# A change to a kernel

A Trainium2 kernel in Tile for eight cores. Each change is traced through the code before it is run; then its result is given, and at the end why.

## The inputs

From the reference program:

~~~python
D_MODEL = 1024
BATCH = 1
SEQ = 512
DEPTH = 2
N_MIXERS = 2
EPS = 1e-6
BLOCK = 128
SWA_HEADS = 16
SWA_KV_HEADS = 2
SWA_HEAD_DIM = 64
WINDOW = 128
SWA_GROUP = SWA_HEADS // SWA_KV_HEADS
SWA_QKV_DIM = (SWA_HEADS + 2 * SWA_KV_HEADS) * SWA_HEAD_DIM
DIFF_HEADS = 8
DIFF_HEAD_DIM = 64
DIFF_QKV_DIM = 3 * DIFF_HEADS * 2 * DIFF_HEAD_DIM
D_FF = 2816
CONV_WIDTH = 3
N_A_LAYERS = (DEPTH + 1) // 2
N_B_LAYERS = DEPTH // 2
kernel_name = "hybrid_swa_sink_diffattn_alibi_convffn"
_drawn_inputs = setup_float32
def setup_float32(seed: int = 0) -> dict:
    key = jax.random.key(0)
    ks = jax.random.split(key, 24)
    f32 = jnp.float32
    def nrm(k, shape, scale):
        return jax.random.normal(k, shape, f32) * scale
    def gain(k, shape):
        return 1.0 + 0.02 * jax.random.normal(k, shape, f32)
    return {
        "x": jax.random.normal(ks[0], (BATCH, SEQ, D_MODEL), f32),
        "mix_pre_g": gain(ks[1], (DEPTH, D_MODEL)),
        "mix_post_g": gain(ks[2], (DEPTH, D_MODEL)),
        "ffn_pre_g": gain(ks[3], (DEPTH, D_MODEL)),
        "ffn_post_g": gain(ks[4], (DEPTH, D_MODEL)),
        "swa_w_qkv": nrm(ks[5], (N_A_LAYERS, D_MODEL, SWA_QKV_DIM), D_MODEL ** -0.5),
        "swa_sinks": nrm(ks[6], (N_A_LAYERS, SWA_HEADS), 1.0),
        "swa_w_o": nrm(ks[7], (N_A_LAYERS, SWA_HEADS * SWA_HEAD_DIM, D_MODEL),
                        (SWA_HEADS * SWA_HEAD_DIM) ** -0.5),
        "diff_w_qkv": nrm(ks[8], (N_B_LAYERS, D_MODEL, DIFF_QKV_DIM), D_MODEL ** -0.5),
        "diff_lam_q1": nrm(ks[9], (N_B_LAYERS, DIFF_HEAD_DIM), 0.1),
        "diff_lam_k1": nrm(ks[10], (N_B_LAYERS, DIFF_HEAD_DIM), 0.1),
        "diff_lam_q2": nrm(ks[11], (N_B_LAYERS, DIFF_HEAD_DIM), 0.1),
        "diff_lam_k2": nrm(ks[12], (N_B_LAYERS, DIFF_HEAD_DIM), 0.1),
        "diff_subln_g": gain(ks[13], (N_B_LAYERS, 2 * DIFF_HEAD_DIM)),
        "diff_w_o": nrm(ks[14], (N_B_LAYERS, DIFF_HEADS * 2 * DIFF_HEAD_DIM, D_MODEL),
                         (DIFF_HEADS * 2 * DIFF_HEAD_DIM) ** -0.5),
        "ffn_w_up": nrm(ks[15], (DEPTH, D_MODEL, 2 * D_FF), D_MODEL ** -0.5),
        "ffn_conv_w": nrm(ks[16], (DEPTH, CONV_WIDTH, 2 * D_FF), CONV_WIDTH ** -0.5),
        "ffn_conv_b": nrm(ks[17], (DEPTH, 2 * D_FF), 0.01),
        "ffn_w_down": nrm(ks[18], (DEPTH, D_FF, D_MODEL), D_FF ** -0.5),
    }
def setup_float32(seed=0):
    import zlib
    import numpy as np
    out = dict(_drawn_inputs(seed))
    spreads = {}
    factors = {'ffn_post_g': 3.284,
     'diff_lam_q1': 20.456,
     'diff_lam_k1': 49.253,
     'diff_subln_g': 40.024,
     'ffn_conv_b': 4.377,
     'diff_lam_q2': 8.0,
     'diff_lam_k2': 8.0}
    for name, (base, spread) in spreads.items():
        noise = np.random.default_rng([zlib.crc32(name.encode()), seed]).standard_normal(out[name].shape)
        drawn = base * np.exp(spread * noise) if base else spread * noise
        out[name] = __import__('jax').numpy.asarray(drawn.astype(out[name].dtype))
    for name, factor in factors.items():
        out[name] = (out[name] * factor).astype(out[name].dtype)
    return out
def setup_inputs():
    return {k: jnp.asarray(v).astype(jnp.bfloat16) for k, v in setup_float32(0).items()}
~~~

## The kernel

This version passes the check below. Parts that the changes do not touch are left out, as marked.

~~~python
import math
from concourse import bass, mybir
BF = mybir.dt.bfloat16
F32 = mybir.dt.float32
ALU = mybir.AluOpType
ACTF = mybir.ActivationFunctionType
GROUPS = [list(range(8))]
P = 128
KT = 8
EPS = 1e-6
LN_EXP = "natural_log_exp_and_others"
GELU = "gelu_apprx_tanh_and_others"
ARS = "abs_reciprocal_sqrt_and_small"
NEG = -1e30
CH = [(0, 128), (128, 128), (256, 96)]
def input_shard_spec():
    axes = ("core_a", "core_b", "hbm")
    return {
        "x": (None, axes, None),
        "swa_sinks": (None, axes),
        "ffn_w_down": (None, axes, None),
    }
def kernel(tc, ins, outs):
    nc = tc.nc
    lam_init = 0.8 - 0.6 * math.exp(-0.3)
    def order(after, before, sync=False):
        cls = mybir.DependencyClass.Sync if sync else mybir.DependencyClass.NoSync
        tc.add_manual_dep(
            after.ins,
            before.ins.name,
            mybir.DependencyInfo(cls, mybir.DependencyReason.DATA),
            reason="order",
        )
    act_state = {"load": None, "users": []}
    def act_set(name):
        ld = nc.scalar.preload_act_table_set(name)
        for u in act_state["users"]:
            order(ld, u)
        act_state["load"], act_state["users"] = ld, []
        return ld
    def act(out, in_, func, **kw):
        r = nc.scalar.activation(out, in_, func, **kw)
        if act_state["load"] is not None:
            order(r, act_state["load"])
        act_state["users"].append(r)
        return r
    with (
        tc.sbuf_pool(name="const", bufs=1) as cp,
        tc.sbuf_pool(name="wts", bufs=1) as wp,
        tc.sbuf_pool(name="work", bufs=2) as sp,
        tc.psum_pool(name="ps", bufs=7) as pp,
        tc.psum_pool(name="wm", bufs=1) as wmp,
        tc.manual_schedule(engines={mybir.EngineType.PE, mybir.EngineType.Activation, mybir.EngineType.DVE,
                                    mybir.EngineType.SP}),
    ):
        wz = cp.tile([P, 512], BF, name="wz")
        nc.vector.memset(wz[:], 0.0)
        wps = wmp.tile([P, 512], F32, name="wps")
        def warm(n, cols=512):
            for _ in range(n):
                nc.tensor.matmul(wps[:, 0:cols], lhsT=wz[:, 0:P], rhs=wz[:, 0:cols], start=True, stop=True)
        def psum(dtype=F32, cols=512):
            return pp.tile([P, cols], dtype, tag="ps", name="ps")
        x = ins["x"]
        xof = wp.tile([P, 512], BF, name="xof")
        nc.scalar.dma_start(out=xof[0:64, :], in_=x[0, :, 0:512])
        nc.sync.dma_start(out=xof[64:128, :], in_=x[0, :, 512:1024])
        xo = [xof[:, 0:256], xof[:, 256:512]]
        act_set(ARS)
        wqkv0 = ins["swa_w_qkv"][0].rearrange("(k p) c -> p k c", p=P)
        gr = cp.tile([P, P], BF, name="gr")
        nc.sync.dma_start(out=gr[0:16, :], in_=ins["mix_pre_g"].rearrange("l (k p) -> (l k) p", p=P))
        wkv = wp.tile([P, KT, 256], BF, name="wkv")
        nc.sync.dma_start(out=wkv[:], in_=wqkv0[:, :, 1024:1280])
        pid = nc.sync.partition_id()
        wq0 = wp.tile([P, KT, P], BF, name="wq0")
        nc.sync.dma_start(out=wq0[:], in_=wqkv0[:, :, bass.ds(pid * 128, 128)])
        sk = cp.tile([P, 2], BF, name="sk")
        nc.sync.dma_start(out=sk[:], in_=ins["swa_sinks"][0:1, :].broadcast_to([P, 2]))
        nc.sync.dma_start(out=gr[16:32, :], in_=ins["ffn_pre_g"].rearrange("l (k p) -> (l k) p", p=P))
        nc.sync.dma_start(out=gr[32:33, :], in_=ins["diff_subln_g"][:, :])
        def load_wo(name):
            t = wp.tile([P, KT, 1024], BF, name=name + "_t")
            src = ins[name][0].rearrange("(k p) c -> p k c", p=P)
            r = []
            for k in range(0, KT, 2):
                r.append(nc.sync.dma_start(out=t[:, k:k + 2, :], in_=src[:, k:k + 2, :]))
            return t, r
        def load_ffn(l):
            up = wp.tile([P, KT, 2, 352], BF, name=f"up{l}")
            src = ins["ffn_w_up"][l].rearrange("(k p) (h f) -> p k h f", p=P, h=2)
            r = []
            for k in range(0, KT, 2):
                for h in range(2):
                    r.append(nc.sync.dma_start(out=up[:, k:k + 2, h, :], in_=src[:, k:k + 2, h, bass.ds(pid * 352, 352)]))
            return up, r
        def load_dn(l):
            r = []
            dn = wp.tile([P, 3, 1024], BF, name=f"dn{l}")
            dsrc = ins["ffn_w_down"][l]
            r.append(nc.sync.dma_start(
                out=dn[:, 0:2, :], in_=dsrc[0:256, :].rearrange("(k p) c -> p k c", p=P)))
            r.append(nc.sync.dma_start(out=dn[0:96, 2, :], in_=dsrc[256:352, :]))
            return dn, r
        gpost = {(n, l): cp.tile([P, 512], BF, name=f"{n}{l}") for n in ("mix_post_g", "ffn_post_g") for l in range(2)}
        lamt = cp.tile([P, 4, 64], BF, name="lamt")
        cw = cp.tile([P, 704], BF, name="cw")
        cwv = cw[:].rearrange("p (h f) -> p h f", h=2)
        def small_loads():
            for j, n in enumerate(["diff_lam_q1", "diff_lam_k1", "diff_lam_q2", "diff_lam_k2"]):
                nc.sync.dma_start(out=lamt[:, j, :], in_=ins[n][0:1, :].broadcast_to([P, 64]))
            nc.sync.dma_start(
                out=cwv[0:6],
                in_=ins["ffn_conv_w"].rearrange("l t (h f) -> (l t) h f", h=2)[:, :, bass.ds(pid * 352, 352)],
            )
            nc.sync.dma_start(
                out=cwv[6:8],
                in_=ins["ffn_conv_b"].rearrange("l (h f) -> l h f", h=2)[:, :, bass.ds(pid * 352, 352)],
            )
            for (n, l), t in gpost.items():
                for j in range(2):
                    nc.sync.dma_start(out=t[64 * j:64 * j + 64, :],
                                      in_=ins[n][l:l + 1, j * 512:(j + 1) * 512].broadcast_to([64, 512]))
        vpid = nc.vector.partition_id()
        ones = cp.tile([P, P], F32, name="ones")
        nc.vector.memset(ones[:], 1.0)
        identf = cp.tile([P, P], F32, name="identf")
        nc.gpsimd.affine_select(out=identf[:], in_=ones[:], compare_op=ALU.is_equal, fill=0.0, base=0,
                                pattern=[[-1, P]], channel_multiplier=1)
        dist = cp.tile([P, 512], F32, name="dist")
        nc.gpsimd.iota(dist[:], pattern=[[-1, 512]], base=384, channel_multiplier=1,
                       allow_small_or_imprecise_dtypes=True)
        epst = cp.tile([P, 1], F32, name="epst")
        nc.vector.memset(epst[:], EPS)
        epso = cp.tile([P, 1], F32, name="epso")
        nc.vector.memset(epso[:], EPS * 2.0 ** -60)
        ident = cp.tile([P, P], BF, name="ident")
        nc.vector.tensor_copy(ident[:], identf[:])
        msk = cp.tile([P, P], F32, name="msk")
        nc.vector.tensor_copy(msk[:], identf[:])
        nc.vector.tensor_copy(msk[0:64, 64:128], identf[0:64, 0:64])
        nc.vector.tensor_copy(msk[64:128, 0:64], identf[64:128, 64:128])
        gT = cp.tile([P, 40], F32, name="gT")
        warm(7)
        slt = cp.tile([P, 24], F32, name="slt")
        slo = cp.tile([P, 3], F32, name="slo")
        bsw = cp.tile([P, 2, 256], F32, name="bsw")
        bdf = cp.tile([P, 512], F32, name="bdf")
        wk = wp.tile([P, KT, 64], BF, name="wk")
        wv = wp.tile([P, KT, 64], BF, name="wv")
        vkv = (vpid // 4) * 64
        sn0 = [[cp.tile([P, 257], F32, name=f"sn{h}{b}") for b in range(4)] for h in range(2)]
        negsk = cp.tile([P, 2], F32, name="negsk")
        def bias_consts():
            for h in range(16):
                nc.vector.memset(slt[:, h:h + 1], -(2.0 ** (-8.0 * (h + 1) / 16)))
            for h in range(8):
                nc.vector.memset(slt[:, 16 + h:17 + h], -(2.0 ** (-(h + 1))))
            nc.vector.tensor_copy(slo[:, 0:2], slt[:, bass.ds(vpid * 2, 2)])
            nc.vector.tensor_copy(slo[:, 2:3], slt[:, bass.ds(vpid + 16, 1)])
            for h in range(2):
                nc.vector.tensor_scalar(out=bsw[:, h, :], in0=dist[:, 256:512], scalar1=slo[:, h:h + 1], scalar2=None,
                                        op0=ALU.mult)
                nc.gpsimd.affine_select(out=bsw[:, h, :], in_=bsw[:, h, :], compare_op=ALU.is_ge, fill=NEG, base=128,
                                        pattern=[[-1, 256]], channel_multiplier=1)
                nc.gpsimd.affine_select(out=bsw[:, h, :], in_=bsw[:, h, :], compare_op=ALU.is_ge, fill=NEG, base=-1,
                                        pattern=[[1, 256]], channel_multiplier=-1)
            nc.vector.tensor_scalar(out=bdf[:], in0=dist[:], scalar1=slo[:, 2:3], scalar2=None, op0=ALU.mult)
            nc.gpsimd.affine_select(out=bdf[:], in_=bdf[:], compare_op=ALU.is_ge, fill=NEG, base=384,
                                    pattern=[[-1, 512]], channel_multiplier=1)
            nc.vector.tensor_scalar(out=negsk[:], in0=sk[:], scalar1=-1.0, scalar2=None, op0=ALU.mult)
            for h in range(2):
                for b in range(4):
                    nc.vector.tensor_copy(sn0[h][b][:, 256:257], negsk[:, h:h + 1])
        def rstd_of(cols, sps=None):
            if sps is None:
                sps = psum()
                for n, c in enumerate(cols):
                    nc.tensor.matmul(sps[:, 0:1], lhsT=msk[:], rhs=c, start=(n == 0), stop=(n == len(cols) - 1))
            rr = sp.tile([P, 2], F32, name="rr")
            act(rr[:, 1:2], sps[:, 0:1], ACTF.Abs_reciprocal_sqrt, scale=1.0 / 1024, bias=epst[:])
            return rr[:, 1:2]
        def ssq_dve(src, c):
            j = sp.tile([P, 256], F32, name="sqv")
            nc.vector.tensor_tensor_reduce(out=j[:], in0=src, in1=src, scale=1.0, scalar=0.0, op0=ALU.mult,
                                           op1=ALU.add, accum_out=c)
        def ssq_act(src, c):
            j = sp.tile([P, 512], BF, name="sqa")
            act(j[:, 0:src.shape[-1]], src, ACTF.Square, accum_out=c)
        H0, H1 = slice(0, 256), slice(256, 512)
        def add_norm(ps, res, g, mg, sq, sps=None):
            rs = rstd_of(sq, sps)
            xb = [sp.tile([P, 256], BF, name=f"xb{a}") for a in range(2)]
            for a, s in enumerate((H0, H1)):
                nc.vector.scalar_tensor_tensor(out=xb[a][:], in0=mg[:, s], scalar=rs, in1=res[:, s], op0=ALU.mult,
                                               op1=ALU.add)
            return [t[:] for t in xb], rs
        def full_res(mg, rs, res):
            xf = sp.tile([P, 512], F32, name="xf")
            nc.vector.scalar_tensor_tensor(out=xf[:], in0=mg[:], scalar=rs, in1=res[:], op0=ALU.mult, op1=ALU.add)
            return xf
        def pre_gather(xb, gcol, name, later, table, w0=5, w1=2, before_tr=None):
            warm(w0)
            sq = sp.tile([P, 2], F32, name="sqp")
            ssq_act(xb[0], sq[:, 0:1])
            ssq_dve(xb[1], sq[:, 1:2])
            rs = rstd_of([sq[:, 0:1], sq[:, 1:2]])
            dg = sp.tile([P, P], BF, name="dg")
            nc.vector.tensor_scalar(out=dg[:], in0=ident[:], scalar1=rs, scalar2=None, op0=ALU.mult)
            warm(w1)
            if before_tr is not None:
                before_tr()
            dst = [wp.tile([P, 8, P], BF, name=f"{name}{a}", tag=f"hall{a}", bufs=2) for a in range(4)]
            with tc.collective(replica_groups=GROUPS, shared_outs=[d[:] for d in dst], sems=4) as cc:
                incs = []
                for a in range(4):
                    hp = psum()
                    nc.tensor.matmul(hp[:, 0:P], lhsT=xb[a // 2][:, (a % 2) * P:(a % 2 + 1) * P], rhs=dg[:],
                                     start=True, stop=True)
                    h = sp.tile([P, P], BF, name=f"hs{a}")
                    gv = gT[:, gcol:gcol + 8].rearrange("p (j c) -> p c j", j=2)[:, a, :]
                    nc.vector.tensor_tensor(out=h[:].rearrange("p (j q) -> p j q", j=2),
                                            in0=hp[:, 0:P].rearrange("p (j q) -> p j q", j=2),
                                            in1=gv.unsqueeze(2).broadcast_to([P, 2, 64]), op=ALU.mult)
                    incs.append(cc.remote_dma_broadcast_einops(dst[a][:], h[:], remote_sem=cc.sems[a],
                                                               repeat="R p f -> S p R f"))
                act_set(table)
                warm(7)
                r = later()
                for a in range(4):
                    cc.wait_inc(cc.sems[a], incs[a], acquire=[dst[a][:]])
            views = [d[:].rearrange("p r (k f) -> p r k f", k=2) for d in dst]
            return [(lambda k=k: views[k // 2][:, :, k % 2, :]) for k in range(KT)], r
        def kb(k):
            return (k % 2) * 4 + k // 2
        lsum = cp.tile([P, 4], F32, name="lsum")
        neglam = cp.tile([P, 1], F32, name="neglam")
        def late_consts():
            ljunk = cp.tile([P, 64], F32, name="ljunk")
            for j in range(2):
                nc.vector.tensor_tensor_reduce(out=ljunk[:], in0=lamt[:, 2 * j, :], in1=lamt[:, 2 * j + 1, :],
                                               scale=1.0, scalar=0.0, op0=ALU.mult, op1=ALU.add,
                                               accum_out=lsum[:, j:j + 1])
            act(lsum[:, 2:4], lsum[:, 0:2], ACTF.Exp)
            nc.vector.tensor_tensor(out=neglam[:], in0=lsum[:, 3:4], in1=lsum[:, 2:3], op=ALU.subtract)
            nc.vector.tensor_scalar(out=neglam[:], in0=neglam[:], scalar1=-lam_init, scalar2=None, op0=ALU.add)
        kTs, v0s, qTs, pbs, PTs, ptp = [], [], [], {}, {}, {}
        oT = wp.tile([P, 8, 64], BF, name="oT0")
        lsum0 = cp.tile([P, 8], F32, name="lsum0")
        negm0 = cp.tile([P, 8], F32, name="negm0")
        ri0 = cp.tile([P, 8], F32, name="ri0")
        def l0_head():
            nc.vector.tensor_copy(wk[:], wkv[:, :, bass.ds(vkv, 64)])
            nc.vector.tensor_copy(wv[:], wkv[:, :, bass.ds(vkv + 128, 64)])
            bias_consts()
        def gains0():
            gp = psum(BF, 1024)
            nc.tensor.transpose(gp[:, 0:16], gr[0:16, :], ident[0:16, 0:16])
            nc.vector.tensor_copy(gT[:, 0:16], gp[:, 0:16])
        h0, _ = pre_gather(xo, 0, "hz", l0_head, LN_EXP, w0=0, w1=1, before_tr=gains0)
        kps, qps, vps = psum(), psum(), psum()
        gate = None
        for ks in (range(2), range(2, 4), range(4, 6), range(6, 8)):
            for k in ks:
                for e in range(2):
                    m = nc.tensor.matmul(kps[64 * e:64 * e + 64, :], lhsT=wk[:, kb(k), :], rhs=h0[k](), start=(k == 0),
                                         stop=(k == 7))
                    gate = gate or m
            for k in ks:
                nc.tensor.matmul(qps[:], lhsT=wq0[:, kb(k), :], rhs=h0[k](), start=(k == 0), stop=(k == 7))
        def v0_mm(i):
            for k in range(KT):
                for e in range(2):
                    nc.tensor.matmul(vps[64 * e:64 * e + 64, i * 64:(i + 1) * 64], lhsT=h0[k]()[:, 2 * i + e, :],
                                     rhs=wv[:, kb(k), :], start=(k == 0), stop=(k == KT - 1))
        wo0, ld = load_wo("swa_w_o")
        for d in ld:
            order(d, gate, sync=True)
        small_loads()
        kT = wp.tile([P, 512], BF, name="kT0")
        for hf in (H0, H1):
            nc.vector.tensor_copy(kT[:, hf], kps[:, hf])
        qT = wp.tile([P, 512], BF, name="qT0")
        for hf in (H0, H1):
            act(qT[:, hf], qps[:, hf], ACTF.Copy, scale=0.125)
        v0 = wp.tile([P, 4, 64], BF, name="v0")
        sps0 = {}
        def stage_s(b):
            w0 = max(0, b - 1) * P
            w = (b + 1) * P - w0
            for h in range(2):
                if b % 2 == 0:
                    sps0[b // 2, h] = psum()
                c = 0 if b == 0 else (P if b == 1 else (b % 2) * 256)
                dst = sps0[b // 2, h][:, c:c + w]
                nc.tensor.matmul(dst, lhsT=qT[64 * h:64 * h + 64, b * P:(b + 1) * P],
                                 rhs=kT[64 * h:64 * h + 64, w0:w0 + w], start=True, stop=True)
                sps0["v", b, h] = dst
        def stage_a(b):
            ktiles = [0] if b == 0 else [b - 1, b]
            o = 256 - len(ktiles) * P
            for h in range(2):
                sn = sn0[h][b]
                c = 2 * b + h
                nc.vector.tensor_tensor_reduce(out=sn[:, o:256], in0=sps0["v", b, h], in1=bsw[:, h, o:256],
                                               scale=-1.0, scalar=negsk[:, h:h + 1], op0=ALU.add, op1=ALU.min,
                                               accum_out=negm0[:, c:c + 1])
                pb = sp.tile([P, 257], BF, name=f"pb{h}", bufs=4)
                act(pb[:, o:257], sn[:, o:257], ACTF.Exp, scale=-1.0, bias=negm0[:, c:c + 1],
                    accum_out=lsum0[:, c:c + 1])
                pbs[b, h] = pb
        def stage_b(b):
            ktiles = [0] if b == 0 else [b - 1, b]
            nj = len(ktiles)
            o = 256 - nj * P
            nc.vector.reciprocal(ri0[:, 2 * b:2 * b + 2], lsum0[:, 2 * b:2 * b + 2])
            pts = []
            for h in range(2):
                pt = psum()
                dg = sp.tile([P, P], BF, name=f"dgs{h}")
                nc.vector.tensor_scalar(out=dg[:], in0=ident[:], scalar1=ri0[:, 2 * b + h:2 * b + h + 1], scalar2=None,
                                        op0=ALU.mult)
                for j in range(nj):
                    nc.tensor.matmul(pt[:, j * P:(j + 1) * P],
                                     lhsT=pbs[b, h][:, o + j * P:o + (j + 1) * P], rhs=dg[:], start=True, stop=True)
                pts.append(pt)
            ptp[b] = pts
        def stage_e(b, h):
            w = P if b == 0 else 256
            pts = ptp[b]
            if h == 0:
                PTs[b] = [sp.tile([P, 256], BF, name=f"PT{g}") for g in range(2)]
            if h == 0:
                act(PTs[b][0][:, 0:w], pts[0][:, 0:w], ACTF.Copy)
            else:
                nc.vector.tensor_copy(PTs[b][1][:, 0:w], pts[1][:, 0:w])
        def stage_c(b):
            ktiles = [0] if b == 0 else [b - 1, b]
            nj = len(ktiles)
            PT = PTs[b]
            ops = psum()
            for h in range(2):
                for j, kt in enumerate(ktiles):
                    nc.tensor.matmul(ops[64 * h:64 * h + 64, 0:P], lhsT=v0[:, kt, :],
                                     rhs=PT[h][:, j * P:(j + 1) * P],
                                     start=(j == 0), stop=(j == nj - 1))
            act(oT[:, 2 * b:2 * b + 2, :], ops[:, 0:P].rearrange("p (s f) -> p s f", s=2), ACTF.Copy)
        v0_mm(0)
        v0_mm(1)
        stage_s(0)
        stage_s(1)
        v0_mm(2)
        v0_mm(3)
        stage_s(2)
        stage_s(3)
        warm(4)
        stage_a(0)
        act(v0[:], vps[:, 0:256].rearrange("p (i d) -> p i d", i=4), ACTF.Copy)
        stage_a(1)
        stage_b(0)
        warm(2)
        stage_e(0, 0)
        stage_a(2)
        stage_e(0, 1)
        stage_b(1)
        stage_e(1, 0)
        stage_a(3)
        stage_c(0)
        warm(2)
        stage_e(1, 1)
        stage_b(2)
        stage_c(1)
        warm(2)
        stage_e(2, 0)
        stage_e(2, 1)
        stage_b(3)
        stage_c(2)
        warm(2)
        stage_e(3, 0)
        stage_e(3, 1)
        stage_c(3)
        late_consts()
        act_set(ARS)
        warm(3)
        def a2a(dst, src):
            with tc.collective(replica_groups=GROUPS, shared_outs=[dst[:]], sems=1) as cc:
                inc = cc.remote_dma_broadcast_einops(dst[:], src[:], remote_sem=cc.sems[0],
                                                     rearrange="R p S f -> S p R f")
                cc.wait_inc(cc.sems[0], inc, acquire=[dst[:]])
        oall0 = wp.tile([P, 8, 64], BF, name="oall0")
        a2a(oall0, oT)
        gp = psum(BF, 1024)
        nc.tensor.transpose(gp[:, 0:33], gr[0:33, :], ident[0:33, 0:33])
        nc.vector.tensor_copy(gT[:, 16:33], gp[:, 16:33])
        sublng = cp.tile([P, 1], F32, name="sublng")
        nc.vector.tensor_scalar(out=sublng[:], in0=gT[:, 32:33], scalar1=1.0 - lam_init, scalar2=None, op0=ALU.mult)
        cp_ps = psum(BF, 1024)
        for h in range(2):
            for m, (o, n) in enumerate(CH):
                nc.tensor.transpose(cp_ps[0:n, (h * 3 + m) * 8:(h * 3 + m) * 8 + 8],
                                    cwv[0:8, h, o:o + n], ident[0:8, 0:8])
        cT = cp.tile([P, 6, 8], F32, name="cT")
        for h in range(2):
# ... lines 404 to 406 left out
        warm(3)
        def oproj(wo, src):
            ps = psum()
            first = None
            for r in range(8):
                for j in range(2):
                    m = nc.tensor.matmul(ps[64 * j:64 * j + 64, :], lhsT=src[:, r, :],
                                         rhs=wo[:, r, j * 512:(j + 1) * 512], start=(r == 0), stop=(r == 7))
                    first = first or m
            return ps, first
        def ffn(l, h, up, dn, g):
            acts, first = [], []
            tiles = [(m, hf) for m in range(3) for hf in range(2)]
            ups = {}
            def up_mm(t, ks):
                m, hf = t
                o, n = CH[m]
                if t not in ups:
                    ups[t] = psum()
                for k in ks:
                    first.append(nc.tensor.matmul(ups[t][0:n, :], lhsT=up[:, kb(k), hf, o:o + n], rhs=h[k](),
                                                  start=(k == 0), stop=(k == KT - 1)))
            cs, gs = {}, {}
            def conv_i(t):
                m, hf = t
                n = CH[m][1]
                w = cT[0:n, hf * 3 + m, :]
                c = cs[t] = sp.tile([P, 512], BF, name=f"c{hf}")
                act(c[0:n, :], ups[t][0:n, :], ACTF.Identity, scale=w[:, 3 * l + 2:3 * l + 3], bias=w[:, 6 + l:7 + l])
            def conv_s(t):
                m, hf = t
                n = CH[m][1]
                u, c, w = ups[t], cs[t], cT[0:n, hf * 3 + m, :]
                nc.vector.scalar_tensor_tensor(out=c[0:n, 1:512], in0=u[0:n, 0:511], scalar=w[:, 3 * l + 1:3 * l + 2],
                                               in1=c[0:n, 1:512], op0=ALU.mult, op1=ALU.add)
                nc.vector.scalar_tensor_tensor(out=c[0:n, 2:512], in0=u[0:n, 0:510], scalar=w[:, 3 * l:3 * l + 1],
                                               in1=c[0:n, 2:512], op0=ALU.mult, op1=ALU.add)
            def gelu(m):
                n = CH[m][1]
                gs[m] = sp.tile([P, 512], BF, name="gl")
                act(gs[m][0:n, :], cs[m, 0][0:n, :], ACTF.Gelu_apprx_tanh)
            def mult(m):
                n = CH[m][1]
                a = wp.tile([P, 512], BF, name=f"act{m}_{l}", tag=f"act{m}", bufs=1)
                nc.vector.tensor_tensor(out=a[0:n, :], in0=gs[m][0:n, :], in1=cs[m, 1][0:n, :], op=ALU.mult)
                acts.append(a)
# ... lines 453 to 464 left out
            fsend = [wp.tile([P, 8, P], BF, name=f"fs{l}{a}", tag=f"fs{a}", bufs=1) for a in range(4)]
            recv = [wp.tile([P, 8, P], BF, name=f"rv{l}{a}", tag=f"rv{a}", bufs=1) for a in range(4)]
            mg = sp.tile([P, 512], F32, name="mg")
            sq = sp.tile([P, 4], F32, name="sq4")
# ... lines 469 to 502 left out
            def mask_mm(a):
                nc.tensor.matmul(sps[:, 0:1], lhsT=msk[:], rhs=sq[:, a:a + 1], start=(a == 0), stop=(a == 3))
            for a in range(4):
# ... lines 506 to 513 left out
                j = sp.tile([P, P], BF, name="sqs", bufs=4)
                act(j[:], fps[:, 0:P], ACTF.Square, accum_out=sq[:, a:a + 1])
                nc.vector.tensor_tensor(out=mg[:, s], in0=fps[:, 0:P], in1=g[:, s], op=ALU.mult)
            mask_mm(3)
            return mg, sps, first[0]
        def mix_tail(wo, oall, g, res, gcol, name):
            ps, first = oproj(wo, oall)
            sq = sp.tile([P, 2], F32, name="sq")
            mg = sp.tile([P, 512], F32, name="mg")
            ssq_act(ps[:], sq[:, 0:1])
            warm(3)
            nc.vector.tensor_tensor(out=mg[:], in0=ps[:], in1=g[:], op=ALU.mult)
            xb, rs = add_norm(ps, res, g, mg, [sq[:, 0:1]])
            h, xf = pre_gather(xb, gcol, name, lambda: full_res(mg, rs, res), GELU)
            return h, xf, first
        up0, ld_ffn0 = load_ffn(0)
        h1, x1, gate0 = mix_tail(wo0, oall0, gpost["mix_post_g", 0], xof, 16, "ha")
        for d in ld_ffn0:
            order(d, gate0, sync=True)
        dn0, late = load_dn(0)
        mg, sq, gate1 = ffn(0, h1, up0, dn0, gpost["ffn_post_g", 0])
        wqkv1 = ins["diff_w_qkv"][0].rearrange("(k p) c -> p k c", p=P)
        wq1 = wp.tile([P, KT, 384], BF, name="wq1")
        for j in range(3):
            late.append(nc.sync.dma_start(out=wq1[:, :, j * P:(j + 1) * P],
                                          in_=wqkv1[:, :, bass.ds(pid * 128 + j * 1024, 128)]))
        up1, r = load_ffn(1)
        late += r
        for d in late:
            order(d, gate1, sync=True)
        xb, rs = add_norm(None, x1, None, mg, None, sq)
        h2, x2 = pre_gather(xb, 8, "hb", lambda: full_res(mg, rs, x1), LN_EXP)
        qps, kpa, kpb = psum(), psum(), psum()
        spd = {(3, 0): psum(), (3, 1): psum()}
        vps = psum()
        gate2 = None
        for ks in (range(2), range(2, 4), range(4, 6), range(6, 8)):
            for k in ks:
                m = nc.tensor.matmul(qps[:], lhsT=wq1[:, kb(k), 0:P], rhs=h2[k](), start=(k == 0), stop=(k == 7))
                gate2 = gate2 or m
            for k in ks:
                for kp, r0 in ((kpa, 0), (kpb, 4)):
                    nc.tensor.matmul(kp[:, 0:256], lhsT=wq1[:, kb(k), P:2 * P], rhs=h2[k]()[:, r0:r0 + 4, :],
                                     start=(k == 0), stop=(k == 7))
        def v_mm(i):
            for k in range(KT):
                for e in range(2):
                    nc.tensor.matmul(vps[64 * e:64 * e + 64, i * P:(i + 1) * P], lhsT=h2[k]()[:, 2 * i + e, :],
                                     rhs=wq1[:, kb(k), 256:384], start=(k == 0), stop=(k == KT - 1))
        wo1, r = load_wo("diff_w_o")
        dn1, r1 = load_dn(1)
        for d in r + r1:
            order(d, gate2, sync=True)
        qT1 = wp.tile([P, 512], BF, name="qT1")
        act(qT1[:], qps[:], ACTF.Copy, scale=0.125)
        kT1 = wp.tile([P, 512], BF, name="kT1")
        act(kT1[:, H0], kpa[:, H0], ACTF.Copy)
        nc.vector.tensor_copy(kT1[:, H1], kpb[:, H0])
        v1 = wp.tile([P, 4, P], BF, name="v1")
        osb = wp.tile([P, 4, P], BF, name="osb")
        oss = wp.tile([P, 4], F32, name="oss")
        lsd = cp.tile([P, 8], F32, name="lsd")
        negmd = cp.tile([P, 8], F32, name="negmd")
        rid = cp.tile([P, 8], F32, name="rid")
        pds = {}
        def d_m(b):
            nk = (b + 1) * P
            for c in range(2):
                if 0 < b < 3:
                    spd[b, c] = psum()
                o = 256 if b == 0 else 0
                t = spd[max(b, 1), c][:, o:o + nk]
                spd["v", b, c] = t
                nc.tensor.matmul(t, lhsT=qT1[64 * c:64 * c + 64, b * P:(b + 1) * P],
                                 rhs=kT1[64 * c:64 * c + 64, 0:nk], start=True, stop=True)
        def d_a(b):
            nk = (b + 1) * P
            for c in range(2):
                z = 2 * b + c
                sn = sp.tile([P, 512], F32, name=f"sd{c}")
# ... lines 594 to 596 left out
                pb = sp.tile([P, 512], BF, name=f"pd{c}", bufs=3)
# ... lines 598 to 600 left out
        def d_b(b):
            nc.vector.reciprocal(rid[:, 2 * b:2 * b + 2], lsd[:, 2 * b:2 * b + 2])
            for c in range(2):
                dg = dgd[b, c] = sp.tile([P, P], BF, name=f"dgs{c}")
# ... lines 605 to 610 left out
        def d_p(b):
            pts = [psum() for _ in range(1 if b < 2 else 2)]
            for j in range(b + 1):
                pt = pts[j // 2][:, (j % 2) * P:(j % 2 + 1) * P]
                for c in range(2):
                    nc.tensor.matmul(pt, lhsT=pds[b, c][:, j * P:(j + 1) * P], rhs=dgd[b, c][:],
                                     start=(c == 0), stop=(c == 1))
            ptp[b] = pts
        def d_e(b):
            nk = (b + 1) * P
            pts = ptp[b]
            PTs[b] = [sp.tile([P, 256], BF, name=f"PT{h}") for h in range(2)]
            w = min(nk, 256)
            nc.vector.tensor_copy(PTs[b][0][:, 0:w], pts[0][:, 0:w])
            if b > 1:
                w = nk - 256
                nc.vector.tensor_copy(PTs[b][1][:, 0:w], pts[1][:, 0:w])
        ops1 = {}
        def d_o(b):
            PT = PTs[b]
            o1 = ops1[b] = psum()
            for j in range(b + 1):
                nc.tensor.matmul(o1[:, 0:P], lhsT=PT[j // 2][:, (j % 2) * P:(j % 2 + 1) * P], rhs=v1[:, j, :], start=(j == 0),
                                 stop=(j == b))
        def d_c(b):
            nc.vector.tensor_scalar(out=osb[:, b, :], in0=ops1[b][:, 0:P], scalar1=2.0 ** 66, scalar2=-(2.0 ** 66),
                                    op0=ALU.min, op1=ALU.max)
        def d_s(b):
            oj = sp.tile([P, P], BF, name="oj")
            act(oj[:], osb[:, b, :], ACTF.Square, scale=2.0 ** -40, accum_out=oss[:, b:b + 1])
        oT1 = wp.tile([P, 8, 64], BF, name="oT1")
        zs = cp.tile([P, 4], F32, name="zs")
        rso = cp.tile([P, 4], F32, name="rso")
        dgt = {}
        def d_z(bs, eng):
            eng.tensor_scalar(out=zs[:, bs], in0=oss[:, bs], scalar1=2.0 ** 48, scalar2=2.0 ** -30,
                              op0=ALU.is_lt, op1=ALU.mult)
        def d_r(bs):
            act(rso[:, bs], oss[:, bs], ACTF.Abs_reciprocal_sqrt, scale=2.0 ** 20 / 128, bias=epso[:])
        def d_g(b, eng):
            dgt[b] = sp.tile([P, P], BF, name=f"dgt{b}")
            eng.tensor_scalar(out=dgt[b][:], in0=ident[:], scalar1=rso[:, b:b + 1], scalar2=zs[:, b:b + 1],
                              op0=ALU.mult, op1=ALU.mult)
        def d_t(b, on_act):
            otp = psum()
            nc.tensor.matmul(otp[:, 0:P], lhsT=osb[:, b, :], rhs=dgt[b][:], start=True, stop=True)
            dst, src = oT1[:, 2 * b:2 * b + 2, :], otp[:, 0:P].rearrange("p (s f) -> p s f", s=2)
            if on_act:
                act(dst, src, ACTF.Copy, scale=sublng[:])
            else:
                nc.vector.tensor_scalar(out=dst, in0=src, scalar1=sublng[:], scalar2=None, op0=ALU.mult)
# ... lines 662 to 717 left out
        oall1 = wp.tile([P, 8, 64], BF, name="oall1")
        a2a(oall1, oT1)
        h3, x3, _ = mix_tail(wo1, oall1, gpost["mix_post_g", 1], x2, 24, "hc")
        mg, sq, _ = ffn(1, h3, up1, dn1, gpost["ffn_post_g", 1])
        xb, rs = add_norm(None, x3, None, mg, None, sq)
        fall = [wp.tile([P, 8, 256], BF, name=f"fall{a}") for a in range(2)]
# ... lines 724 to 734 left out
~~~

## The check

Each version is built for the chip and then run in the instruction-level simulator with its race detector on. The run must end, and the outputs must be finite and agree with the reference within bounds. A version can fail by a data race, a semaphore race, a deadlock, NaN or inf, wrong values, a read of memory that it has not written, or a refusal by the build. The simulator fills memory that was never written with NaN and refuses most reads of bytes that still belong to an earlier tile. Tile gives a tile its slot at its first write; tiles of one tag take their slots in the order in which the code first writes them, while other ready work may be reordered; a deadlock over slots is found when the kernel is built.

## Change 1, to the kernel above

~~~diff
--- before.py
+++ after.py
@@ -16,34 +16,22 @@
 def input_shard_spec():
     axes = ("core_a", "core_b", "hbm")
     return {
-        "x": (None, axes, None),
         "swa_sinks": (None, axes),
         "ffn_w_down": (None, axes, None),
     }
 def kernel(tc, ins, outs):
     nc = tc.nc
     lam_init = 0.8 - 0.6 * math.exp(-0.3)
-    def order(after, before, sync=False):
-        cls = mybir.DependencyClass.Sync if sync else mybir.DependencyClass.NoSync
+    def order(after, before):
         tc.add_manual_dep(
             after.ins,
             before.ins.name,
-            mybir.DependencyInfo(cls, mybir.DependencyReason.DATA),
+            mybir.DependencyInfo(mybir.DependencyClass.Sync, mybir.DependencyReason.DATA),
             reason="order",
         )
-    act_state = {"load": None, "users": []}
     def act_set(name):
-        ld = nc.scalar.preload_act_table_set(name)
-        for u in act_state["users"]:
-            order(ld, u)
-        act_state["load"], act_state["users"] = ld, []
-        return ld
-    def act(out, in_, func, **kw):
-        r = nc.scalar.activation(out, in_, func, **kw)
-        if act_state["load"] is not None:
-            order(r, act_state["load"])
-        act_state["users"].append(r)
-        return r
+        nc.scalar.preload_act_table_set(name)
+    act = nc.scalar.activation
     with (
         tc.sbuf_pool(name="const", bufs=1) as cp,
         tc.sbuf_pool(name="wts", bufs=1) as wp,
@@ -51,7 +39,7 @@
         tc.psum_pool(name="ps", bufs=7) as pp,
         tc.psum_pool(name="wm", bufs=1) as wmp,
         tc.manual_schedule(engines={mybir.EngineType.PE, mybir.EngineType.Activation, mybir.EngineType.DVE,
-                                    mybir.EngineType.SP}),
+                                    mybir.EngineType.SP, mybir.EngineType.Pool}),
     ):
         wz = cp.tile([P, 512], BF, name="wz")
         nc.vector.memset(wz[:], 0.0)
@@ -62,25 +50,32 @@
         def psum(dtype=F32, cols=512):
             return pp.tile([P, cols], dtype, tag="ps", name="ps")
         x = ins["x"]
+        wqkv0 = ins["swa_w_qkv"][0].rearrange("(k p) c -> p k c", p=P)
+        wkv = wp.tile([P, KT, 256], BF, name="wkv")
+        wqr = wp.tile([P, KT, P], BF, name="wqr")
+        xT = [wp.tile([P, KT, P], BF, name=f"xT{t}") for t in range(4)]
+        gr = cp.tile([P, P], BF, name="gr")
+        sk = cp.tile([P, 2], BF, name="sk")
+        def load_xT(t):
+            nc.sync.dma_start_transpose(out=xT[t][:], in_=x[0, t * P:(t + 1) * P, :])
+        nc.scalar.dma_start(out=gr[0:16, :], in_=ins["mix_pre_g"].rearrange("l (k p) -> (l k) p", p=P))
+        nc.scalar.dma_start(out=sk[:], in_=ins["swa_sinks"][0:1, :].broadcast_to([P, 2]))
+        act_set(LN_EXP)
+        nc.sync.dma_start(out=wkv[:], in_=wqkv0[:, :, 1024:1280])
+        load_xT(0)
+        pid = nc.sync.partition_id()
+        nc.sync.dma_start(out=wqr[:], in_=wqkv0[:, :, bass.ds(pid * 128, 128)])
+        for t in range(1, 4):
+            load_xT(t)
         xof = wp.tile([P, 512], BF, name="xof")
-        nc.scalar.dma_start(out=xof[0:64, :], in_=x[0, :, 0:512])
-        nc.sync.dma_start(out=xof[64:128, :], in_=x[0, :, 512:1024])
-        xo = [xof[:, 0:256], xof[:, 256:512]]
-        act_set(ARS)
-        wqkv0 = ins["swa_w_qkv"][0].rearrange("(k p) c -> p k c", p=P)
-        gr = cp.tile([P, P], BF, name="gr")
-        nc.sync.dma_start(out=gr[0:16, :], in_=ins["mix_pre_g"].rearrange("l (k p) -> (l k) p", p=P))
-        wkv = wp.tile([P, KT, 256], BF, name="wkv")
-        nc.sync.dma_start(out=wkv[:], in_=wqkv0[:, :, 1024:1280])
-        pid = nc.sync.partition_id()
-        wq0 = wp.tile([P, KT, P], BF, name="wq0")
-        nc.sync.dma_start(out=wq0[:], in_=wqkv0[:, :, bass.ds(pid * 128, 128)])
-        sk = cp.tile([P, 2], BF, name="sk")
-        nc.sync.dma_start(out=sk[:], in_=ins["swa_sinks"][0:1, :].broadcast_to([P, 2]))
-        nc.sync.dma_start(out=gr[16:32, :], in_=ins["ffn_pre_g"].rearrange("l (k p) -> (l k) p", p=P))
-        nc.sync.dma_start(out=gr[32:33, :], in_=ins["diff_subln_g"][:, :])
+        def load_own():
+            for j in range(2):
+                nc.sync.dma_start(out=xof[64 * j:64 * j + 64, :],
+                                  in_=x[0, bass.ds(pid * 64, 64), 512 * j:512 * j + 512])
+            nc.sync.dma_start(out=gr[16:32, :], in_=ins["ffn_pre_g"].rearrange("l (k p) -> (l k) p", p=P))
+            nc.sync.dma_start(out=gr[32:33, :], in_=ins["diff_subln_g"][:, :])
         def load_wo(name):
-            t = wp.tile([P, KT, 1024], BF, name=name + "_t")
+            t = wp.tile([P, KT, 1024], BF, name=name + "_t", tag="wo", bufs=1)
             src = ins[name][0].rearrange("(k p) c -> p k c", p=P)
             r = []
             for k in range(0, KT, 2):
@@ -137,9 +132,6 @@
         ident = cp.tile([P, P], BF, name="ident")
         nc.vector.tensor_copy(ident[:], identf[:])
         msk = cp.tile([P, P], F32, name="msk")
-        nc.vector.tensor_copy(msk[:], identf[:])
-        nc.vector.tensor_copy(msk[0:64, 64:128], identf[0:64, 0:64])
-        nc.vector.tensor_copy(msk[64:128, 0:64], identf[64:128, 64:128])
         gT = cp.tile([P, 40], F32, name="gT")
         warm(7)
         slt = cp.tile([P, 24], F32, name="slt")
@@ -148,6 +140,7 @@
         bdf = cp.tile([P, 512], F32, name="bdf")
         wk = wp.tile([P, KT, 64], BF, name="wk")
         wv = wp.tile([P, KT, 64], BF, name="wv")
+        wq0 = wp.tile([P, KT, P], BF, name="wq0")
         vkv = (vpid // 4) * 64
         sn0 = [[cp.tile([P, 257], F32, name=f"sn{h}{b}") for b in range(4)] for h in range(2)]
         negsk = cp.tile([P, 2], F32, name="negsk")
@@ -165,13 +158,17 @@
                                         pattern=[[-1, 256]], channel_multiplier=1)
                 nc.gpsimd.affine_select(out=bsw[:, h, :], in_=bsw[:, h, :], compare_op=ALU.is_ge, fill=NEG, base=-1,
                                         pattern=[[1, 256]], channel_multiplier=-1)
-            nc.vector.tensor_scalar(out=bdf[:], in0=dist[:], scalar1=slo[:, 2:3], scalar2=None, op0=ALU.mult)
-            nc.gpsimd.affine_select(out=bdf[:], in_=bdf[:], compare_op=ALU.is_ge, fill=NEG, base=384,
-                                    pattern=[[-1, 512]], channel_multiplier=1)
             nc.vector.tensor_scalar(out=negsk[:], in0=sk[:], scalar1=-1.0, scalar2=None, op0=ALU.mult)
             for h in range(2):
                 for b in range(4):
                     nc.vector.tensor_copy(sn0[h][b][:, 256:257], negsk[:, h:h + 1])
+        def late_bias():
+            nc.vector.tensor_scalar(out=bdf[:], in0=dist[:], scalar1=slo[:, 2:3], scalar2=None, op0=ALU.mult)
+            nc.gpsimd.affine_select(out=bdf[:], in_=bdf[:], compare_op=ALU.is_ge, fill=NEG, base=384,
+                                    pattern=[[-1, 512]], channel_multiplier=1)
+            nc.vector.tensor_copy(msk[:], identf[:])
+            nc.vector.tensor_copy(msk[0:64, 64:128], identf[0:64, 0:64])
+            nc.vector.tensor_copy(msk[64:128, 0:64], identf[64:128, 64:128])
         def rstd_of(cols, sps=None):
             if sps is None:
                 sps = psum()
@@ -244,58 +241,66 @@
             act(lsum[:, 2:4], lsum[:, 0:2], ACTF.Exp)
             nc.vector.tensor_tensor(out=neglam[:], in0=lsum[:, 3:4], in1=lsum[:, 2:3], op=ALU.subtract)
             nc.vector.tensor_scalar(out=neglam[:], in0=neglam[:], scalar1=-lam_init, scalar2=None, op0=ALU.add)
-        kTs, v0s, qTs, pbs, PTs, ptp = [], [], [], {}, {}, {}
+        pbs, PTs, ptp = {}, {}, {}
         oT = wp.tile([P, 8, 64], BF, name="oT0")
         lsum0 = cp.tile([P, 8], F32, name="lsum0")
         negm0 = cp.tile([P, 8], F32, name="negm0")
         ri0 = cp.tile([P, 8], F32, name="ri0")
-        def l0_head():
-            nc.vector.tensor_copy(wk[:], wkv[:, :, bass.ds(vkv, 64)])
-            nc.vector.tensor_copy(wv[:], wkv[:, :, bass.ds(vkv + 128, 64)])
-            bias_consts()
-        def gains0():
-            gp = psum(BF, 1024)
-            nc.tensor.transpose(gp[:, 0:16], gr[0:16, :], ident[0:16, 0:16])
-            nc.vector.tensor_copy(gT[:, 0:16], gp[:, 0:16])
-        h0, _ = pre_gather(xo, 0, "hz", l0_head, LN_EXP, w0=0, w1=1, before_tr=gains0)
-        kps, qps, vps = psum(), psum(), psum()
-        gate = None
-        for ks in (range(2), range(2, 4), range(4, 6), range(6, 8)):
-            for k in ks:
-                for e in range(2):
-                    m = nc.tensor.matmul(kps[64 * e:64 * e + 64, :], lhsT=wk[:, kb(k), :], rhs=h0[k](), start=(k == 0),
-                                         stop=(k == 7))
-                    gate = gate or m
-            for k in ks:
-                nc.tensor.matmul(qps[:], lhsT=wq0[:, kb(k), :], rhs=h0[k](), start=(k == 0), stop=(k == 7))
-        def v0_mm(i):
+        bias_consts()
+        gp = psum(BF, 1024)
+        nc.tensor.transpose(gp[:, 0:16], gr[0:16, :], ident[0:16, 0:16])
+        nc.vector.tensor_copy(gT[:, 0:16], gp[:, 0:16])
+        vkva = (nc.scalar.partition_id() // 4) * 64
+        nc.vector.tensor_tensor(out=wk[:], in0=wkv[:, :, bass.ds(vkv, 64)],
+                                in1=gT[:, 0:8].unsqueeze(2).broadcast_to([P, KT, 64]), op=ALU.mult)
+        for k in range(KT):
+            act(wv[:, k, :], wkv[:, k, bass.ds(vkva + 128, 64)], ACTF.Copy, scale=gT[:, k:k + 1])
+        kT = [wp.tile([P, P], BF, name=f"kT0{t}") for t in range(4)]
+        qT = [wp.tile([P, P], BF, name=f"qT0{t}") for t in range(4)]
+        v0 = [wp.tile([P, 64], BF, name=f"v0{t}") for t in range(4)]
+        R = [cp.tile([P, P + 1], F32, name=f"R{t}") for t in range(4)]
+        gs0, kqv = {}, {}
+        def gram(t):
+            gs0[t] = psum()
+            for k in range(KT):
+                nc.tensor.matmul(gs0[t][:, 0:P], lhsT=xT[t][:, k, :], rhs=xT[t][:, k, :], start=(k == 0),
+                                 stop=(k == KT - 1))
+        def kv_mm(t):
+            kqv[t] = psum()
             for k in range(KT):
                 for e in range(2):
-                    nc.tensor.matmul(vps[64 * e:64 * e + 64, i * 64:(i + 1) * 64], lhsT=h0[k]()[:, 2 * i + e, :],
-                                     rhs=wv[:, kb(k), :], start=(k == 0), stop=(k == KT - 1))
-        wo0, ld = load_wo("swa_w_o")
-        for d in ld:
-            order(d, gate, sync=True)
-        small_loads()
-        kT = wp.tile([P, 512], BF, name="kT0")
-        for hf in (H0, H1):
-            nc.vector.tensor_copy(kT[:, hf], kps[:, hf])
-        qT = wp.tile([P, 512], BF, name="qT0")
-        for hf in (H0, H1):
-            act(qT[:, hf], qps[:, hf], ACTF.Copy, scale=0.125)
-        v0 = wp.tile([P, 4, 64], BF, name="v0")
+                    nc.tensor.matmul(kqv[t][64 * e:64 * e + 64, 0:P], lhsT=wk[:, k, :], rhs=xT[t][:, k, :],
+                                     start=(k == 0), stop=(k == KT - 1))
+            for k in range(KT):
+                nc.tensor.matmul(kqv[t][:, 256:320], lhsT=xT[t][:, k, :], rhs=wv[:, k, :], start=(k == 0),
+                                 stop=(k == KT - 1))
+        def q_mm(t):
+            for k in range(KT):
+                nc.tensor.matmul(kqv[t][:, P:256], lhsT=wq0[:, k, :], rhs=xT[t][:, k, :], start=(k == 0),
+                                 stop=(k == KT - 1))
+        def rows(t):
+            d = sp.tile([P, P], F32, name="gd")
+            nc.vector.tensor_tensor(out=d[:], in0=gs0[t][:, 0:P], in1=identf[:], op=ALU.mult)
+            o = 256
+            nc.tensor.matmul(gs0[t][:, o:o + P], lhsT=ones[:], rhs=d[:], start=True, stop=True)
+            nc.tensor.matmul(gs0[t][:, o + P:o + P + 1], lhsT=d[:], rhs=ones[:, 0:1], start=True, stop=True)
+            ln = sp.tile([P, P + 1], F32, name="lnr")
+            act(ln[:], gs0[t][:, o:o + P + 1], ACTF.Ln, scale=1.0 / 1024, bias=epst[:])
+            act(R[t][:], ln[:], ACTF.Exp, scale=-0.5)
+        def evac(t):
+            nc.vector.tensor_tensor(out=kT[t][:], in0=kqv[t][:, 0:P], in1=R[t][:, 0:P], op=ALU.mult)
+            nc.vector.scalar_tensor_tensor(out=qT[t][:], in0=kqv[t][:, P:256], scalar=0.125, in1=R[t][:, 0:P],
+                                           op0=ALU.mult, op1=ALU.mult)
+            act(v0[t][:], kqv[t][:, 256:320], ACTF.Copy, scale=R[t][:, P:P + 1])
         sps0 = {}
         def stage_s(b):
-            w0 = max(0, b - 1) * P
-            w = (b + 1) * P - w0
+            ks = [0] if b == 0 else [b - 1, b]
+            ps = psum()
             for h in range(2):
-                if b % 2 == 0:
-                    sps0[b // 2, h] = psum()
-                c = 0 if b == 0 else (P if b == 1 else (b % 2) * 256)
-                dst = sps0[b // 2, h][:, c:c + w]
-                nc.tensor.matmul(dst, lhsT=qT[64 * h:64 * h + 64, b * P:(b + 1) * P],
-                                 rhs=kT[64 * h:64 * h + 64, w0:w0 + w], start=True, stop=True)
-                sps0["v", b, h] = dst
+                for j, kt in enumerate(ks):
+                    nc.tensor.matmul(ps[:, h * 256 + j * P:h * 256 + j * P + P], lhsT=qT[b][64 * h:64 * h + 64, :],
+                                     rhs=kT[kt][64 * h:64 * h + 64, :], start=True, stop=True)
+                sps0["v", b, h] = ps[:, h * 256:h * 256 + len(ks) * P]
         def stage_a(b):
             ktiles = [0] if b == 0 else [b - 1, b]
             o = 256 - len(ktiles) * P
@@ -341,47 +346,70 @@
             ops = psum()
             for h in range(2):
                 for j, kt in enumerate(ktiles):
-                    nc.tensor.matmul(ops[64 * h:64 * h + 64, 0:P], lhsT=v0[:, kt, :],
+                    nc.tensor.matmul(ops[64 * h:64 * h + 64, 0:P], lhsT=v0[kt][:],
                                      rhs=PT[h][:, j * P:(j + 1) * P],
                                      start=(j == 0), stop=(j == nj - 1))
             act(oT[:, 2 * b:2 * b + 2, :], ops[:, 0:P].rearrange("p (s f) -> p s f", s=2), ACTF.Copy)
-        v0_mm(0)
-        v0_mm(1)
+        gram(0)
+        kv_mm(0)
+        rows(0)
+        warm(5)
+        nc.vector.tensor_tensor(out=wq0[:, 0:4, :], in0=wqr[:, 0:4, :],
+                                in1=gT[:, 0:4].unsqueeze(2).broadcast_to([P, 4, P]), op=ALU.mult)
+        for k in range(4, KT):
+            act(wq0[:, k, :], wqr[:, k, :], ACTF.Copy, scale=gT[:, k:k + 1])
+        q_mm(0)
+        evac(0)
+        gram(1)
+        kv_mm(1)
+        q_mm(1)
         stage_s(0)
+        rows(1)
+        stage_a(0)
+        evac(1)
+        gram(2)
+        kv_mm(2)
+        q_mm(2)
         stage_s(1)
-        v0_mm(2)
-        v0_mm(3)
-        stage_s(2)
-        stage_s(3)
-        warm(4)
-        stage_a(0)
-        act(v0[:], vps[:, 0:256].rearrange("p (i d) -> p i d", i=4), ACTF.Copy)
+        rows(2)
         stage_a(1)
         stage_b(0)
-        warm(2)
+        evac(2)
+        gram(3)
+        kv_mm(3)
+        q_mm(3)
+        stage_s(2)
+        rows(3)
         stage_e(0, 0)
+        stage_e(0, 1)
         stage_a(2)
-        stage_e(0, 1)
         stage_b(1)
+        evac(3)
+        stage_c(0)
+        stage_s(3)
         stage_e(1, 0)
         stage_a(3)
-        stage_c(0)
-        warm(2)
         stage_e(1, 1)
         stage_b(2)
         stage_c(1)
-        warm(2)
+        warm(1)
         stage_e(2, 0)
+        stage_b(3)
         stage_e(2, 1)
-        stage_b(3)
         stage_c(2)
         warm(2)
         stage_e(3, 0)
         stage_e(3, 1)
         stage_c(3)
+        warm(4)
+        wo0, ld = load_wo("swa_w_o")
+        load_own()
+        small_loads()
+        gatet = cp.tile([P, 2], F32, name="gatet")
+        nc.gpsimd.tensor_copy(gatet[:], lsum0[:, 4:6])
+        late_bias()
         late_consts()
         act_set(ARS)
-        warm(3)
         def a2a(dst, src):
             with tc.collective(replica_groups=GROUPS, shared_outs=[dst[:]], sems=1) as cc:
                 inc = cc.remote_dma_broadcast_einops(dst[:], src[:], remote_sem=cc.sems[0],
@@ -529,7 +557,7 @@
         up0, ld_ffn0 = load_ffn(0)
         h1, x1, gate0 = mix_tail(wo0, oall0, gpost["mix_post_g", 0], xof, 16, "ha")
         for d in ld_ffn0:
-            order(d, gate0, sync=True)
+            order(d, gate0)
         dn0, late = load_dn(0)
         mg, sq, gate1 = ffn(0, h1, up0, dn0, gpost["ffn_post_g", 0])
         wqkv1 = ins["diff_w_qkv"][0].rearrange("(k p) c -> p k c", p=P)
@@ -540,7 +568,7 @@
         up1, r = load_ffn(1)
         late += r
         for d in late:
-            order(d, gate1, sync=True)
+            order(d, gate1)
         xb, rs = add_norm(None, x1, None, mg, None, sq)
         h2, x2 = pre_gather(xb, 8, "hb", lambda: full_res(mg, rs, x1), LN_EXP)
         qps, kpa, kpb = psum(), psum(), psum()
@@ -563,7 +591,7 @@
         wo1, r = load_wo("diff_w_o")
         dn1, r1 = load_dn(1)
         for d in r + r1:
-            order(d, gate2, sync=True)
+            order(d, gate2)
         qT1 = wp.tile([P, 512], BF, name="qT1")
         act(qT1[:], qps[:], ACTF.Copy, scale=0.125)
         kT1 = wp.tile([P, 512], BF, name="kT1")
~~~

### Trace

1. The diff, in order.
 - Spec: `x` is no longer sharded. `order` is always Sync. `act_set` and `act` lose their table edges. Pool joins the manual schedule.
 - Loads: `xT[0..3]` come by `dma_start_transpose`. `wqr` is raw wq. `gr` and `sk` load from ACT. `load_own` loads `xof` and `gr[16:33]`. Tag `wo` has bufs=1.
 - `msk` and `bdf` move to `late_bias`; `wq0` becomes a computed tile.
 - Layer 0: the "hz" gather goes. `gram`, `kv_mm`, `q_mm`, `rows` and `evac` arrive, with per-block `kT`, `qT`, `v0`, `R`. `stage_s` now takes one PSUM tile for both heads.
 - Stage order is rewritten. `gatet`, late loads and late constants follow it.
 - Four `order` calls lose `sync=True`.

2. Does an unsharded `x` still give each core its own rows? `x[0, bass.ds(pid * 64, 64), ...]` gives pid 0 rows 0-63, pid 3 rows 192-255 and pid 7 rows 448-511. The halves land on partitions 0-63 and 64-127 of `xof`, the earlier layout. `load_own` precedes `mix_tail`, the first reader. Sound.

3. Can a table load slip past an activation without its edges? ACT is in the manual schedule, so its written order is its issue order, and the Trainium skill gives ScalarE a strict FIFO. LN_EXP is set before the first Ln and Exp; ARS follows the Exp in `late_consts`. Closed.

4. Feature order. The old operand `h0[k]` used the gathered order, hence `kb(k)`. `xT[t][p, k, tok]` is `x[tok, k*128+p]`, so `wk[:, k, :]` at k = 0, 4, 7 holds matching rows. `gT[:, k]` is row k of `gr[0:16]`, layer 0 of `mix_pre_g`. `wq0` takes k 0-3 from DVE and 4-7 from ACT, so all eight are written before `q_mm(0)`. The transposes use one stream (SP), two-byte data and an SBUF target, as the Trainium skill requires of a DMA transpose. They feed data that the first a2a needs; Tile serializes them against remote sends.

5. `gram(t)` fills columns 0-127 of `gs0[t]` with the Gram matrix; `d` keeps its diagonal. `ones.T @ d` puts the row of sums in 256-383, and `d.T @ ones` puts the column of sums in 384. Ln reads 256-384, all written. `R = exp(-0.5 ln)` is the inverse root: columns 0-127 scale K and Q by token along the free dimension, column 128 scales V by partition. The mean square plus EPS is positive, so no NaN. Right.

6. `kqv[t]`: K in 0-127, V in 256-319, Q in 128-255. Does one group's start spoil another? The two K groups interleave, but `e=0` writes quadrants 0-1 and `e=1` quadrants 2-3. V starts after K's last matmul, and Q after V's. A start clears bits and keeps data, so the finished columns survive. All operands span 128 partitions, so only column tiles differ for K.

7. Slots of `ps`, seven. In written order at `stage_s(2)`: two `pt` tiles of block 0, `gs0[3]`, `kqv[3]` and S2, which is five. `rows(3)` releases one, `stage_e(0, *)` two, `stage_a(2)` one. At `stage_b(1)` three are live. No written point exceeds seven, and readers come in order, so no slot cycle. `PT`: block 2's first write follows `stage_c(0)`, which frees block 0. Tag `wo`: wo1 waits on oproj of layer 0, long before. No deadlock.

8. `stage_s`, now with one tile:
 `ps = psum()`
 `lhsT=qT[b][64 * h:64 * h + 64, :]`, `rhs=kT[kt][64 * h:64 * h + 64, :]`, output `ps[:, h * 256 + j * P:...]`.
 A tile of 512 fp32 is 2048 bytes, one bank. For b=0: h=0 writes columns 0-127 with operands on partitions 0-63; h=1 writes 256-383 with operands on 64-127. For b=1 and b=3 there are four matmuls: h=0 at 0 and 128, h=1 at 256 and 384. Every output covers all four quadrants of that bank.

9. Is anything between the h=0 and h=1 matmuls that orders their writes? The operand start partitions 0 and 64 put them in different row tiles. The Trainium skill, in its PSUM page, says different row tiles may not access one bank at the same time and that software must synchronize them; disjoint columns do not help, since two such writes of one tiling mode into one bank × quadrant raise the collision. The TensorE page adds that matmuls on distinct row groups run concurrently, starting about 4 ns apart. Between `h=0, j=last` and `h=1, j=0` the code has no wait and no other instruction. Both are on PE, where Tile gives queue order only, which does not cover row tiles.

10. Did the old form have this? `sps0[b // 2, h] = psum()` held one tile per head, so each bank saw one row tile; layer 1's `spd[b, c]` does the same per half. The change merges the two heads into one bank. The suspicion stands and recurs at all four blocks.

11. Other places. `stage_c` and `stage_b` contract over all 128 partitions, so no row tiles. `evac` reads one bank from DVE and ACT, which Tile serializes by bank. `gatet` reads `lsum0[:, 4:6]`, written by `stage_a(2)` earlier. `msk` is written in `late_bias` before `rstd_of`. `gr[16:33]` loads before the second transpose. `stage_a(0)` reads `ps[:, 0:128]` and `ps[:, 256:384]`, both written.

12. Weighing: arithmetic, slots, tables and loads hold in the printed lines. One fault is met on the ordinary schedule, first at `stage_s(0)`: unordered TensorE writes from row tiles 0 and 64 into one bank. The expected failure is a PSUM bank conflict under the race detector. The doubt left is whether the simulator models the overlap of row tiles.

Verdict before the run: it fails with a data race (chance of passing: 21 in 100).

### Result

The version failed with a data race.

~~~text
concourse.bass_interp.WorkerRaceCondition: Worker process crashed during simulation: 1 (exit code 1), 2 (exit code 1), 3 (exit code 1), 4 (exit code 1), 5 (exit code 1), 6 (exit code 1), 7 (exit code 1), 8 (exit code 1)
Worker 1 raised bass_rust.PsumBankConflict: PSUM bank conflict (core 0): PE WRITE(ps_368) and the earlier PE WRITE(ps_368) both use PSUM bank 4, partitions 0-31, and nothing orders them: the earlier instruction is PE instruction #190 and engine PE is only synchronized with PE instructions through #108. PSUM collision: two Tensor Engine matmuls from different row tiles (stationary operands at SBUF partitions 0 and 64, tiling mode 64x128) write the same PSUM bank quadrant (partitions 0-127 and 0-127) without ordering. The PE array runs different row tiles of one tiling mode concurrently; on trn2 [cut]
Prior Instruction I-369 :  PE Matmult out=[dt.float32@ps_368_set:[[512, 128], [1, 128]]] in=[dt.bfloat16@kT00_248_set:[[128, 64], [1, 128]], dt.bfloat16@qT00_252_set:[[128, 64], [1, 128]]] start_tensor_calc=True stop_tensor_calc=True tile_size=(64, 128) tile_position=(0, 0) ldweights=False  layer=timed_kernel
Current Instruction I-370 :  PE Matmult out=[dt.float32@ps_368_set+256:[[512, 128], [1, 128]]] in=[dt.bfloat16@kT00_248_set+8192:[[128, 64], [1, 128]], dt.bfloat16@qT00_252_set+8192:[[128, 64], [1, 128]]] start_tensor_calc=True stop_tensor_calc=True tile_size=(64, 128) tile_position=(64, 0) ldweights=False  update:S[PE_88]+=34 layer=timed_kernel
Prior Instruction Traceback:
File "kernel.py", line 366, in kernel
stage_s(0)
File "kernel.py", line 301, in stage_s
nc.tensor.matmul(ps[:, h * 256 + j * P:h * 256 + j * P + P], lhsT=qT[b][64 * h:64 * h + 64, :],
~~~

## Trying a fix

Step 9 found this fault. In `stage_s(0)`, I-369 (`tile_position=(0, 0)`) and I-370 (`tile_position=(64, 0)`) both write `ps_368` in bank 4, unordered. The single `ps = psum()` brings it about. Each head needs its own PSUM tile, at all four blocks.

~~~diff
--- before.py
+++ after.py
@@ -296,6 +296,6 @@
         def stage_s(b):
             ks = [0] if b == 0 else [b - 1, b]
-            ps = psum()
             for h in range(2):
+                ps = psum()
                 for j, kt in enumerate(ks):
                     nc.tensor.matmul(ps[:, h * 256 + j * P:h * 256 + j * P + P], lhsT=qT[b][64 * h:64 * h + 64, :],
~~~

The two heads' tiles are live together, so they hold different banks; each bank then sees one row tile. The new risk is slots: the peak comes at `stage_s(2)`, with two `pt` tiles of block 0, `gs0[3]`, `kqv[3]` and two score tiles, six of seven. Every later reader follows in written order, so no slot cycle arises. What remains is a fault in the later collectives or late loads that the early stop hid. Chance of passing: 84 in 100.

The patched version passed the check.

The run confirms that one PSUM tile per head removes the conflict at all four blocks, that seven slots suffice, and that the check finds no later fault; the version was not run on a chip. The patch cures the fault by giving the two row tiles separate banks. It gives up the change's single score tile for both heads, so each block holds two `ps` slots there. No other printed place needs mending.

## Why change 1 failed

The deciding rule, in the Trainium skill's PSUM page and in the message, is that different row tiles of one tiling mode may not write one bank quadrant without synchronization. Before the change, `sps0[b // 2, h] = psum()` gave each head its own bank. A chip would be harmed: the skill page reports the collision error, status 1004, measured for such pairs at four or more fp32 columns per matmul, and these write 128.

The trace in hindsight. The trace's forecast was right, and step 9, with the operands laid out in step 8, decided it. Step 10 correctly found what protected the earlier kernel.
Step 1 is false in "Four `order` calls lose `sync=True`": three do (`ld_ffn0`, `late`, `r + r1`); the fourth, on `gate`, is deleted with its loop.
The result settles the doubt of step 12: the detector does model row-tile overlap. The patched version shows the rest of the layer-0 rewrite, with its column tiles of K in one bank, acceptable to the checker; it settles nothing about the chip.

To carry over. When PSUM tiles are merged, compare the start partitions of the matmul operands: matmuls of one tiling mode that start at different row tiles, such as 0 and 64, and whose outputs share a quadrant need separate banks or a synchronization, even where their output columns are disjoint.
